# A change to a kernel

A Trainium2 kernel in raw Bass. Each change is traced through the code before it is run; then its result is given, and at the end why.

## The inputs

From the reference program:

~~~python
D_MODEL = 1024
BATCH = 1
SEQ = 512
DEPTH = 2
GLA_HEADS = 4
GLA_DK = 64
GLA_DV = 128
GLA_RANK = 16
GLA_TAU = 16.0
GLA_CHUNK = 64
DIFF_HEADS = 4
DIFF_DH = 64
DIFF_DV = 2 * DIFF_DH
Q_BLOCK = 128
A_QK = GLA_HEADS * GLA_DK
A_V = GLA_HEADS * GLA_DV
B_QK = DIFF_HEADS * 2 * DIFF_DH
B_V = DIFF_HEADS * DIFF_DV
EVEN_IN = 2 * A_QK + 2 * A_V + GLA_RANK + 2 * B_QK + B_V
EVEN_MIX = A_V + B_V
DIL_PATTERNS = ((128, 1), (512, 4), (2048, 16))
DIL_GROUPS = 3
DIL_HEADS = 4
DIL_DH = 128
ODD_IN = DIL_GROUPS * 3 * DIL_HEADS * DIL_DH
ODD_MIX = DIL_HEADS * DIL_DH
D_FF = 2816
CONV_W = 3
EPS = 1e-6
N_EVEN = (DEPTH + 1) // 2
N_ODD = DEPTH // 2
GRID_W = 64
CTX_LEN = 256
HEAD_DIM = 64
ATTN_WIDTH = D_MODEL // 2
N_Q_HEADS = ATTN_WIDTH // HEAD_DIM
N_KV_HEADS = 2
Q_GROUP = N_Q_HEADS // N_KV_HEADS
KV_WIDTH = N_KV_HEADS * HEAD_DIM
ATTN_SCALE = HEAD_DIM ** -0.5
ROPE_THETA = 10000.0
POOL_WINDOWS = (2, 4, 8, 16)
POOL_WIDTH = D_MODEL - ATTN_WIDTH
CHUNK = 128
N_MOD = 9
def setup_inputs(seed=0):
    out = dict(first_inputs(seed))
    for name, value in second_inputs(seed + 1).items():
        if name != "x":
            out[name + "_2"] = value
    return out
def setup_inputs(seed=0):
    import zlib
    import numpy as np
    out = dict(_drawn_inputs(seed))
    spreads = {}
    factors = {'norm_ffn': 2.999,
     'ev_b_a': 2.961,
     'ev_gla_gain': 6.311,
     'ev_dq_gain': 4.566,
     'ev_dk_gain': 4.969,
     'ev_lq1': 6.184,
     'ev_lk1': 8.0,
     'ev_diff_gain': 4.793,
     'od_q_gain': 8.0,
     'od_k_gain': 8.0,
     'ffn_conv_b': 6.192,
     'ctx_2': 8.0,
     'c_ctx_2': 4.253,
     'b_mod_2': 5.589,
     'norm_g_2': 3.245,
     'qk_norm_g_2': 8.0,
     'pool_scale_2': 8.0,
     'v_norm_g_2': 21.575,
     'b_sp_2': 31.081,
     'ev_lq2': 8.0,
     'ev_lk2': 8.0}
    for name, (base, spread) in spreads.items():
        noise = np.random.default_rng([zlib.crc32(name.encode()), seed]).standard_normal(out[name].shape)
        drawn = base * np.exp(spread * noise) if base else spread * noise
        out[name] = __import__('jax').numpy.asarray(drawn.astype(out[name].dtype))
    for name, factor in factors.items():
        out[name] = (out[name] * factor).astype(out[name].dtype)
    return out
~~~

## The kernel

This version passes the check below. Parts that the changes do not touch are left out, as marked.

~~~python
from contextlib import ExitStack
import numpy as np
import concourse.bass as bass
from concourse import mybir
F32 = mybir.dt.float32
F32R = mybir.dt.float32r
U32 = mybir.dt.uint32
ALU = mybir.AluOpType
ACT = mybir.ActivationFunctionType
AX_X = mybir.AxisListType.X
P = 128
D = 1024
# ... lines 13 to 15 left out
CTX = 256
FF = 2816
FC = FF // P
SLAB = 2048
WPOOL = 512
# ... lines 21 to 39 left out
NSLAB = _n
# ... lines 41 to 47 left out
EXTRA = {}
for _name, (_last, _i, _next) in HALVED.items():
    assert PLAN[_next][0] == PLAN[_last][0] + _i + 4
    for _j in range(2):
        EXTRA[PLAN[_next][0] + _j] = _j
# ... lines 53 to 61 left out
def pool_part(s):
    first, count = PLAN["ctx_ffn"]
    return WPOOL // 2 if first <= s < first + count else WPOOL
# ... lines 65 to 75 left out
SUMS = {n: [(c, 0, S) for c in range(4)] + [(c, a, a + HS) for a in (0, HS) for c in range(4, 8)] if n in HALVED
        else [(c, 0, TOKENS[n]) for c in range(8)] for n in NORM}
UNITS = {n: [(c, a, a + HS) for a in range(0, TOKENS[n], HS) for c in range(8)] for n in NORM}
# ... lines 79 to 126 left out
class Run:
    def __init__(self, name, r, first, end):
        self.name, self.r = name, r
        self.c0, self.n = first, end - first
# ... lines 131 to 135 left out
    def chunk(self, k):
        return self.c0 + k - self.k0
# ... lines 138 to 160 left out
for _name in SEVEN:
    for _a, _b in SEVEN_RUNS:
        RUNS.append(Run(_name, len(RUNS), _a, _b))
        RUNS[-1].base = _n
        assert RUNS[-1].k0 % 2 == 1
# ... lines 166 to 183 left out
assert sorted(MOD_ORDER) == list(range(NBLOCK))
def build(nc, w_rank, stream, mod_stream, c_rows, params, xT, ctxT, keep, k_even, k_odd, k_a, w_a2, pool_w, w_spT, b_sp, out):
    def ts(i, n):
        return bass.ts(i, n)
    with ExitStack() as es:
        def sb(name, shape, dt=F32):
            return es.enter_context(nc.sbuf_tensor(name, shape, dt))
        def sem(name):
            return es.enter_context(nc.semaphore(name))
# ... lines 193 to 201 left out
        raw = sb("raw", [P, 2, SLAB])
        whi = sb("whi", [P, 2, SLAB], F32R)
        wlo = sb("wlo", [P, 2, SLAB], F32R)
        stg_r, sq_r = scope([("stg_r", [P, 2, S], F32R), ("sq_r", [P, 2, S], F32R)])
        stg = sb("stg", [P, 2, S])
# ... lines 207 to 224 left out
        _, mid_hi, mid_lo, sg, cg, cv = scope([
            ("below_mid", [P, PAD_MID]), ("mid_hi", [P, 2, 8, S], F32R), ("mid_lo", [P, 2, 8, S], F32R), ("sg", [P, 2, S]),
# ... lines 227 to 233 left out
        fhi, flo = [v[:].rearrange("p s n -> p (s n)") for v in (whi, wlo)]
# ... lines 235 to 238 left out
        def raw_a2(s):
            return raw[:, s % 2, R_A12:R_A12 + 1024].rearrange("p (b n) -> p b n", b=2)
        h_ctx = mid_lo[:, 1]
        stgh = stg[:].rearrange("p b (h n) -> p (b h) n", n=HS)
# ... lines 243 to 269 left out
        pairs = [es.enter_context(nc.psum_tensor(f"banks{i}", [P, 2, 512], F32)) for i in range(4)]
        flat = [p_[:].rearrange("p b n -> p (b n)") for p_ in pairs]
        bank = [pairs[i // 2][:, i % 2, :] for i in range(8)]
        acc = [[bank[0], bank[1]], [bank[2], bank[3]]]
        aux = bank[4:8]
        raw_loaded = [sem("raw_loaded0"), sem("raw_loaded1")]
        whi_done = sem("whi_done")
# ... lines 277 to 282 stand in the diff
        hi_done = sem("hi_done")
        lo_done = sem("lo_done")
        x_written = sem("x_written")
        x_loaded = [sem(f"x_loaded{c}") for c in range(DC)]
        par_loaded = sem("par_loaded")
        stage_loaded = sem("stage_loaded")
        sq_ready = sem("sq_ready")
# ... lines 290 to 358 left out
        def sq_hi(n, T=S):
            return stg_r[:, n % 2, 0:T]
        def sq_lo(n, T=S):
# ... lines 362 to 379 left out
        def w_hi(s):
            return xhi[:, EXTRA[s]] if s in EXTRA else whi[:, s % 2]
        def w_lo(s):
            return xlo[:, EXTRA[s]] if s in EXTRA else wlo[:, s % 2]
# ... lines 384 to 396 left out
        def mid_of(c):
            i = c if c < 12 else c - 8 if c < 16 else c - 16
            return (mid_hi[:, 0, i], mid_lo[:, 0, i]) if i < 8 else (mx_hi[:, i - 8], mx_lo[:, i - 8])
# ... lines 400 to 415 left out
        def _(sp):
            sp.dma_start(raw[:, 0, 0:NRANK], w_rank).then_inc(raw_loaded[0], 16)
            sp.dma_start(raw[:, 1, 0:HW], stream[0][:, 0:HW]).then_inc(raw_first, 16)
            for c in range(DC):
                sp.dma_start(x[:, c, :], xT[c * P:(c + 1) * P, :]).then_inc(x_loaded[c], 16)
                if c == 0:
                    sp.dma_start(raw[:, 1, HW:], stream[0][:, HW:]).then_inc(raw_loaded[1], 16)
            def load(s, slot, at):
                sp.wait_ge(wlo_done, s - 1)
                sp.wait_ge(wlo_pool_done, s - 1)
                sp.dma_start(raw[:, slot, :], at).then_inc(raw_loaded[slot], 16)
            def loads(a, b):
                with sp.Fori(0, (b - a) // 2) as i:
                    for j in range(2):
                        load(a + j + 2 * i, (a + j) % 2,
                             stream[bass.ds(a - 1 + j + 2 * i, 1), :, :].rearrange("a p n -> (a p) n"))
# ... lines 432 to 437 left out
            loads(first, NSLAB)
# ... lines 439 to 443 left out
        def _(pe):
            mm = nc.tensor.matmul
            def slab_split(s):
                pe.wait_ge(whi_done, s + 1)
                pe.wait_ge(wlo_done, s + 1)
                pe.wait_ge(wlo_pool_done, s + 1)
            def w_tile(w, slot, kc, j, n=P):
                return w[:, slot, kc * 256 + j * P:kc * 256 + j * P + n]
# ... lines 452 to 455 left out
            def half_out(s, kc, K, js, a_hi, a_lo, at, order=None):
                h, lo = w_hi(s), w_lo(s)
# ... lines 458 to 463 left out
            def unit_ready(norm, u):
                pe.wait_ge(hi_done, SPLIT[norm][0] + u + 1)
                pe.wait_ge(lo_done, SPLIT[norm][0] + u + 1)
            def stat(norm, k):
                cnt = len(SUMS[norm]) - 1
                a, b = (0, TOKENS[norm]) if norm not in HALVED else (k * HS, k * HS + HS)
                pe.wait_ge(sum_done, SUM_AT[norm] + (7 if norm in HALVED and k == 0 else cnt))
# ... lines 471 to 473 left out
            def first_pair(norm):
# ... lines 475 to 483 left out
                for i in range(2):
# ... lines 485 to 488 left out
                    last.then_inc(slab_done, 1)
            def halved(norm, a_hi, a_lo, K, split0, after={}):
# ... lines 491 to 499 left out
                for i in (2, 3):
                    s = s0 + i
                    for j in range(2):
                        for kc in range(K):
                            w = slice(kc * 256 + j * P, kc * 256 + (j + 1) * P)
                            last = three(aux[i][:, j * HS:j * HS + HS], w_hi(s)[:, w], w_lo(s)[:, w],
                                         a_hi[:, kc, HS:], a_lo[:, kc, HS:], kc == 0, kc == K - 1)
                    last.then_inc(slab_done, 1)
# ... lines 508 to 510 left out
            def slab_out(s, slot, a_hi, a_lo, K, T, js=(0, 1), split0=None, after={}, banks=None):
                slab_split(s)
                for kc in range(K):
                    if split0 is not None:
                        pe.wait_ge(hi_done, split0 + kc + 1)
                        pe.wait_ge(lo_done, split0 + kc + 1)
                    for j in js:
                        o = (banks or acc[slot])[j][:, 0:T]
                        hi, lo = w_tile(whi, slot, kc, j), w_tile(wlo, slot, kc, j)
                        if T == CTX:
                            both = acc[slot][j][:]
# ... lines 522 to 525 left out
                            elif kc == 0:
# ... lines 527 to 535 left out
                    if kc == K - 1:
                        last.then_inc(slab_done, 1)
                    if kc in after:
                        after[kc]()
            def slab_tokens(s, slot, tiles, col0=0, ncol=256, after={}):
                slab_split(s)
                for i, tok in enumerate(tiles):
                    o = acc[slot][i // 2][:, 256 * (i % 2):256 * (i % 2) + ncol]
                    for kc in range(DC):
                        w_h = whi[:, slot, kc * 256 + col0:kc * 256 + col0 + ncol]
                        w_l = wlo[:, slot, kc * 256 + col0:kc * 256 + col0 + ncol]
# ... lines 547 to 550 left out
                    if i == len(tiles) - 1:
                        last.then_inc(slab_done, 1)
                    if i in after:
                        after[i]()
            def slab_pair(s, tiles, after={}, between=None, norm=None):
                for part in range(2):
                    if part == 0:
                        slab_split(s)
                    for i, tok in enumerate(tiles):
# ... lines 560 to 563 left out
                        o, slot = pair_bank(s, i), (s + part) % 2
                        for k in range(4):
                            kc = 4 * part + k
                            w_h, w_l = whi[:, slot, k * S:k * S + S], wlo[:, slot, k * S:k * S + S]
# ... lines 568 to 573 left out
                        if i == 3:
                            last.then_inc(slab_done, 1)
# ... lines 576 to 618 left out
            def down_slab(s, chunks, split0=None, js=(0, 1)):
                slab_split(s)
                for kc, c in enumerate(chunks):
                    if split0 is not None:
                        pe.wait_ge(hi_done, split0 + c + 1)
                        pe.wait_ge(lo_done, split0 + c + 1)
# ... lines 625 to 628 left out
                last.then_inc(slab_done, 1)
# ... lines 630 to 642 left out
            def seven_products(run):
# ... lines 644 to 652 left out
                for k in run.slabs():
# ... lines 654 to 673 left out
                    product(W_W, *h_block(1, 1), r1, False, True).then_inc(slab_done, 1)
# ... lines 675 to 744 left out
            def query_step(kc):
                for j in range(2):
                    w = slice(kc * 256 + j * P, kc * 256 + j * P + P)
                    last = three(acc[(s + 1) % 2][j], whi[:, (s + 1) % 2, w], wlo[:, (s + 1) % 2, w], u_hi[:, kc, :],
# ... lines 749 to 760 left out
            last.then_inc(slab_done, 1)
# ... lines 762 to 768 left out
            last.then_inc(slab_done, 1)
# ... lines 770 to 929 left out
            slot = s % 2
            for kc in range(DC):
                pe.wait_ge(hc_hi_done, kc + 1)
                pe.wait_ge(hc_lo_done, kc + 1)
                for j in range(2):
                    last = three(acc[slot][j][:, 0:CTX], w_tile(whi, slot, kc, j), w_tile(wlo, slot, kc, j),
                                 hc_hi[:, kc, :], hc_lo[:, kc, :], kc == 0, kc == 7)
            last.then_inc(slab_done, 1)
# ... lines 938 to 989 left out
            for p in range(16):
                if p == 0:
                    pass
                elif p < 15:
# ... lines 994 to 1035 left out
        def _(act):
# ... lines 1037 to 1039 left out
                ins.then_inc(act_step, 1)
                act.wait_ge(act_step, step[0])
            A = nc.scalar.activation
            def split_next(s, i2=0, halves=(0, 1)):
                if s + 2 < NSLAB:
                    mid, end = columns_of(s + 2)
                    act.wait_ge(raw_loaded[s % 2], 16 * ((s + 2) // 2 + 1) + 8 * i2)
# ... lines 1047 to 1052 stand in the diff
                c, a, b = SUMS[norm][k]
                x_ready(act, norm, c, first_half=(a == 0 and b == HS and norm in HALVED))
                if k == 0:
                    if STAT_AT[norm]:
                        act.wait_ge(stat_done, STAT_AT[norm])
                    dst = ss[:, a:b]
                else:
                    if k >= 3:
                        act.wait_ge(sum_done, SUM_AT[norm] + k - 2)
                    dst = sq[:, k % 2, a:b]
                A(dst, res[TOKENS[norm]][:, c, a:b], ACT.Square).then_inc(sq_ready, 1)
# ... lines 1064 to 1069 stand in the diff
                                                             name=nc.get_next_instruction_name(),
                                                             engine=mybir.EngineType.Activation))
            def inv_rms(src, tmp, dst):
                link(A(tmp, src, ACT.Ln, bias=par[:, PC["eps"]:PC["eps"] + 1]))
                return A(dst, tmp, ACT.Exp, scale=-0.5)
            def inverse(name, k=0):
                a, b = (0, TOKENS[name]) if name not in HALVED else (k * HS, k * HS + HS)
# ... lines 1077 to 1081 left out
            def unit_hi(norm, u):
# ... lines 1083 to 1089 left out
                if shift is None:
                    A(dst, y, ACT.Copy).then_inc(hi_done, 1)
                else:
                    A(dst, y, ACT.Identity, bias=shift).then_inc(hi_done, 1)
            def halved(norm, then=None):
# ... lines 1095 to 1099 left out
                split_extra(s0 + 4)
# ... lines 1101 to 1103 left out
                if norm == "cffn1":
                    square(norm, 6)
                    square(norm, 7)
                    split_extra(s0 + 5)
                else:
                    split_extra(s0 + 5)
# ... lines 1110 to 1126 left out
            def split_hi(n, dst, T=S):
                act.wait_ge(stg_ready, n + 1)
                A(dst, stg[:, n % 2, 0:T], ACT.Copy).then_inc(hi_done, 1)
# ... lines 1130 to 1142 left out
            def head_step(name, i, s, srcs):
# ... lines 1144 to 1147 left out
                act.wait_ge(whi_done, s + 3)
# ... lines 1149 to 1153 left out
            def head_norm(name, srcs, ready):
                n0 = HN[name][0]
                cnt = len(srcs)
                for i in range(cnt + 2):
                    if i < cnt:
# ... lines 1159 to 1162 left out
                hn_count[0] = n0 + cnt
            def mod_load(m, used, i2, per):
# ... lines 1165 to 1167 left out
                else:
                    src = mod_stream[bass.ds(m + per * i2, 1), :, :].rearrange("a p n -> (a p) n")
                act.dma_start(mraw[:, m % 2], src).then_inc(mod_loaded[m % 2], 16)
            def ffn(name, kind, T, layer, middle=None, early=None, each=None):
                s0, n0 = slab_of(name), SPLIT[name][0]
                def chunk(s, slot, c, i2, n, dst):
                    b = n % 2
                    g, v = acc[slot][0][:, 0:T], acc[slot][1][:, 0:T]
# ... lines 1176 to 1178 left out
                    act.wait_ge(slab_done, s + 1 + i2)
                    if kind == "conv":
# ... lines 1181 to 1183 left out
                        A(cg[:, b, 0:T], g, ACT.Identity, scale=par[:, bass.ds(wc + 2 * 2 * FC + c + i2, 1)],
                          bias=par[:, bass.ds(bc + c + i2, 1)]).then_inc(center_done, 1)
                        A(cv[:, b, 0:T], v, ACT.Identity, scale=par[:, bass.ds(wc + 2 * 2 * FC + FC + c + i2, 1)],
                          bias=par[:, bass.ds(bc + FC + c + i2, 1)]).then_inc(center_done, 1)
# ... lines 1188 to 1201 left out
                    A(dst, stg[:, b, 0:T], ACT.Copy).then_inc(hi_done, 1)
# ... lines 1203 to 1207 left out
                def up(s, c0, cnt, slot_mid, between=None):
                    assert (n0 + c0) % 2 == 0
                    silu_table()
                    for j in range(2):
                        chunk(s + j, (s + j) % 2, c0 + j, 0, n0 + c0 + j, mid_hi[:, slot_mid, j, 0:T])
                    if between:
                        between()
                    with act.Fori(0, cnt // 2 - 1) as i:
                        silu_table()
                        for j in range(2):
                            chunk(s + 2 + j, (s + j) % 2, c0 + 2 + j, 2 * i, n0 + c0 + 2 + j,
                                  mid_hi[:, slot_mid, bass.ds(2 * i + 2 + j, 1), 0:T])
# ... lines 1220 to 1240 left out
            def run_first(run):
                k = run.k0
                act.wait_ge(slab_done, k - 1)
                act.wait_ge(raw_loaded[k % 2], 16 * (k // 2 + 1))
                A(fhi[:, W_A21:W_A21 + 512], raw[:, k % 2, R_A21:R_A21 + 512], ACT.Copy).then_inc(str_hi, 1)
# ... lines 1246 to 1248 left out
                A(fhi[:, W_A22:W_A22 + 512], raw[:, k % 2, R_A22:R_A22 + 512], ACT.Copy).then_inc(str_first_hi, 1)
            def run_second(run):
                k = run.k0
                act.wait_ge(slab_done, k)
                A(fhi[:, W_X:W_X + 512], xy[:, 0], ACT.Copy).then_inc(str_hi, 1)
                A(fhi[:, W_A12:W_A12 + 512], raw[:, k % 2, R_A12:R_A12 + 512], ACT.Copy).then_inc(whi_half, 1)
                act.wait_ge(wlo_pool_done, k + 1)
                A(fhi[:, W_W:W_W + 512], zw[:, 1], ACT.Copy).then_inc(whi_done, 1)
# ... lines 1257 to 1263 left out
            def next_split(s):
                if s + 2 in RUN_AT:
                    run_first(RUN_AT[s + 2])
                elif s + 1 in RUN_AT:
# ... lines 1268 to 1270 left out
            def ffn_seven(name):
                s0, n0 = slab_of(name), SPLIT[name][0]
                runs = [r for r in RUNS if r.name == name]
                def mid_high(c):
                    act.wait_ge(stg_ready, n0 + c + 1)
                    A(mid_of(c)[0], stg[:, (n0 + c) % 2, :], ACT.Copy).then_inc(hi_done, 1)
# ... lines 1277 to 1279 left out
                def normal(c):
                    s, n = s0 + slab_of_chunk(c), n0 + c
                    act.wait_ge(slab_done, s + 1)
# ... lines 1283 to 1289 left out
                def seven(run, k):
                    c = run.chunk(k)
                    n, last = n0 + c, k == run.e
                    if not last:
                        act.wait_ge(str_prod, run.product(k, "Q1"))
                        act.wait_ge(raw_loaded[(k + 1) % 2], 16 * ((k + 1) // 2 + 1))
                        A(fhi[:, W_A21:W_A21 + 512], raw[:, (k + 1) % 2, R_A21:R_A21 + 512], ACT.Copy).then_inc(str_hi, 1)
# ... lines 1297 to 1306 left out
                    if not last:
                        act.wait_ge(str_sum, run.sums(k + 1, "Z"))
                        A(fhi[:, W_Z:W_Z + 512], zw[:, 0], ACT.Copy).then_inc(str_hi, 1)
                        act.wait_ge(str_prod, run.product(k, "Q5"))
                        A(whi[:, :, W_X:W_X + 512], xy, ACT.Copy).then_inc(str_hi, 1)
                    else:
                        mid, end = columns_of(k + 1)
# ... lines 1314 to 1319 stand in the diff
                    A(sg[:, n % 2, 0:HS], c21, ACT.Silu).then_inc(str_silu, 1)
                    if not last:
                        take_a(run, k + 1)
                        act.wait_ge(str_prod, run.product(k, "Q4"))
                        A(whi[:, :, W_A12:W_A12 + 512], raw_a2(k + 1), ACT.Copy).then_inc(whi_half, 1)
                    act.wait_ge(slab_done, k + 1)
                    A(sg[:, n % 2, HS:], acc[k % 2][0][:, 0:HS], ACT.Silu).then_inc(silu_done, 1)
                    if not last:
                        act.wait_ge(wlo_pool_done, k + 2)
                        A(fhi[:, W_W:W_W + 512], zw[:, 1], ACT.Copy).then_inc(whi_done, 1)
# ... lines 1330 to 1332 left out
                for c in range(runs[0].c0):
# ... lines 1334 to 1378 left out
            def take(name, i, dst, w=S):
                s = slab_of(name, i)
                act.wait_ge(slab_done, s + 1)
# ... lines 1382 to 1387 left out
            A(whi[:, 0, 0:NRANK], raw[:, 0, 0:NRANK], ACT.Copy).then_inc(whi_done, 1)
            act.wait_ge(raw_first, 16)
            A(whi[:, 1, 0:HW], raw[:, 1, 0:HW], ACT.Copy).then_inc(whi_first, 1)
            act.wait_ge(gain_loaded, 16)
            def scaled_hi(c):
                x_ready(act, "mix0", c)
                A(u_hi[:, c, :], x[:, c, :], ACT.Copy, scale=norm_scale("mix0", c)).then_inc(u_hi_done, 1)
            scaled_hi(0)
            act.wait_ge(raw_loaded[1], 16)
            A(whi[:, 1, HW:], raw[:, 1, HW:], ACT.Copy).then_inc(whi_done, 1)
# ... lines 1398 to 1417 left out
            def gla_pair(p):
# ... lines 1419 to 1422 left out
                link(A(gt[:, 1, :], gt[:, 0, :], ACT.Exp, scale=-1.0))
# ... lines 1424 to 1426 left out
                A(gt[:, 0, :], gb[:, p, :], ACT.Exp, scale=1.0 / 16)
                A(gt[:, 1, :], gb[:, p, :], ACT.Exp, scale=-1.0 / 16)
                A(decay[:, p, :], gb[:, p, 63:S:64], ACT.Exp, scale=1.0 / 16)
                act.wait_ge(gla["b"], 2 * p + 2)
                A(gt[:, 3, :], gt[:, 2, :], ACT.Exp, scale=1.0 / 16).then_inc(gla["lastdiff"], 1)
            def pair_out(s, dst0, dst2):
                act.wait_ge(pair_half, PAIRS.index(s) + 1)
                A(dst0, pair_bank(s, 0), ACT.Copy).then_inc(pair_act, 1)
                act.wait_ge(slab_done, s + 2)
# ... lines 1436 to 1444 left out
            for i in range(2):
                s = slab_of("even_in", 5 + i)
                act.wait_ge(slab_done, s + 1)
# ... lines 1448 to 1489 left out
            act.wait_ge(slab_done, slab_of("odd_in0"))
            act.dma_start(ko[:], k_odd).then_inc(stage_loaded, 16)
            for ps in range(2):
# ... lines 1493 to 1512 left out
                act.wait_ge(slab_done, s + 1)
# ... lines 1514 to 1517 left out
                def odd_hi(j):
                    act.wait_ge(stg_ready, SPLIT["odd"][0] + j + 1)
                    A(h_hi[:, j, :], oo[:, j, :], ACT.Copy).then_inc(hi_done, 1)
# ... lines 1521 to 1558 left out
            act.wait_ge(slab_done, slab_of("a_in"))
# ... lines 1560 to 1583 left out
            act.wait_ge(slab_done, slab_of("ctx_kv") + 1)
# ... lines 1585 to 1611 left out
            act.wait_ge(slab_done, slab_of("a_in2") + 1)
# ... lines 1613 to 1634 left out
            def c_u(i):
                s = slab_of("c_in", i if i < 2 else i + 4)
                act.wait_ge(slab_done, s + 1)
# ... lines 1638 to 1644 left out
            for i in range(2):
                s = slab_of("c_in", 2 + 2 * i)
                split_next(s)
                for t in range(TT):
                    if t == 0:
                        act.wait_ge(pair_half, PAIRS.index(s) + 1)
                    if t == 2:
                        act.wait_ge(slab_done, s + 2)
# ... lines 1653 to 1657 left out
            act.wait_ge(whi_done, slab_of("c_in", 5) + 3)
# ... lines 1659 to 1663 left out
            A(vss[:, 8:12], vss[:, 4:8], ACT.Exp, scale=-0.5).then_inc(cmix["rs"], 1)
            act.wait_ge(cmix["rs"], 1)
            for t in range(2):
                A(vt[:, t, :], vt[:, t, :], ACT.Copy, scale=vss[:, 8 + t:9 + t]).then_inc(cmix["v"], 1)
            c_u(2)
            s = slab_of("c_in", 7)
            act.wait_ge(slab_done, s + 1)
            def c_hi(j):
                act.wait_ge(stg_ready, SPLIT["c"][0] + j + 1)
                A(h_hi[:, j, :], u[:, j, :], ACT.Copy).then_inc(hi_done, 1)
# ... lines 1674 to 1685 left out
        def _(dve):
# ... lines 1687 to 1692 left out
            def split_next(s, i2=0, halves=(0, 1)):
                if s + 2 < NSLAB:
                    mid, end = columns_of(s + 2)
                    if 0 in halves and pool_part(s) < mid:
                        dve.wait_ge(whi_half, s + 1 + i2)
                        dve.wait_ge(slab_done, s + 1 + i2)
# ... lines 1699 to 1702 left out
                    dve.wait_ge(whi_done, s + 3 + i2)
# ... lines 1704 to 1706 left out
            def stg_free(n):
                if n >= 2:
                    dve.wait_ge(hi_done, n - 1)
                    dve.wait_ge(lo_done, n - 1)
            def split_extra(s):
                dve.wait_ge(whi_half, s - 1)
                V.tensor_tensor(w_lo(s)[:, WPOOL:HW], raw[:, s % 2, WPOOL:HW], w_hi(s)[:, WPOOL:HW].bitcast(F32),
                                ALU.subtract)
                dve.wait_ge(whi_done, s + 1)
                V.tensor_tensor(w_lo(s)[:, HW:], raw[:, s % 2, HW:], w_hi(s)[:, HW:].bitcast(F32),
                                ALU.subtract).then_inc(wlo_done, 1)
            def add_square(norm, k):
# ... lines 1719 to 1722 left out
                V.tensor_tensor(ss[:, a:b], ss[:, a:b], sq[:, k % 2, a:b], ALU.add).then_inc(sum_done, 1)
            def unit_y(norm, u):
# ... lines 1725 to 1729 left out
                if free > 0:
                    dve.wait_ge(hi_done, free)
                    dve.wait_ge(lo_done, free)
# ... lines 1733 to 1736 left out
            def unit_lo(norm, u):
                c, a, b = UNITS[norm][u]
                dve.wait_ge(hi_done, SPLIT[norm][0] + u + 1)
# ... lines 1740 to 1743 left out
                if shift is None:
                    V.tensor_tensor(dst, y, hi, ALU.subtract).then_inc(lo_done, 1)
                else:
                    V.scalar_tensor_tensor(out=dst, in0=y, scalar=shift, in1=hi, op0=ALU.add, op1=ALU.subtract)\
                        .then_inc(lo_done, 1)
            def units(norm):
                cnt = len(UNITS[norm])
# ... lines 1751 to 1755 left out
            def residual_half(s, r, gate, first_half, order):
                if first_half:
                    dve.wait_ge(half_done, order)
                else:
                    dve.wait_ge(slab_done, s + 1)
# ... lines 1761 to 1808 left out
            def residual(s, r, T, gate):
                i = s[1]
                split = next_split if r[0] in SEVEN else split_next
                dve.wait_ge(slab_done, s[0] + i + 1)
                for j in range(2):
                    if j and s[0] + i == NSLAB - 1:
                        dve.wait_ge(slab_done, NSLAB + 1)
# ... lines 1816 to 1832 left out
            def sum_xy(run, k):
                r = raw[:, k % 2]
                dve.wait_ge(raw_loaded[k % 2], 16 * (k // 2 + 1))
                V.tensor_tensor(xy, r[:, R_A11:R_A11 + 512].unsqueeze(1).to_broadcast([P, 2, 512]), r.rearrange("p (b n) -> p b n", b=2)[:, :, R_A12:R_A12 + 512],
                                ALU.add).then_inc(str_sum, 1)
            def sum_z(run, k):
                dve.wait_ge(str_sum, run.sums(k, "XY"))
                V.tensor_tensor(zw[:, 0], xy[:, 0], raw[:, k % 2, R_A21:R_A21 + 512], ALU.add).then_inc(str_sum, 1)
            def sum_w(run, k):
                dve.wait_ge(str_sum, run.sums(k, "Z"))
                V.tensor_tensor(zw[:, 1], zw[:, 0], raw[:, k % 2, R_A22:R_A22 + 512], ALU.add).then_inc(wlo_pool_done, 1)
            def run_first(run):
# ... lines 1845 to 1850 left out
                w_low(W_A21, raw[:, k % 2, R_A21:R_A21 + 512]).then_inc(str_lo, 1)
                sum_z(run, k)
                dve.wait_ge(wlo_pool_done, k)
# ... lines 1854 to 1860 left out
            def run_second(run):
# ... lines 1862 to 1864 left out
                dve.wait_ge(whi_half, k - 1)
                w_low(W_A12, raw[:, k % 2, R_A12:R_A12 + 512]).then_inc(wlo_done, 1)
                dve.wait_ge(whi_done, k + 1)
# ... lines 1868 to 1875 left out
            def ffn_seven(name, gate, early=None):
# ... lines 1877 to 1913 left out
                def free(n):
                    dve.wait_ge(hi_done, n - 1)
                    dve.wait_ge(lo_done, n - 1)
                def normal(c):
# ... lines 1918 to 1920 left out
                    V.tensor_tensor(stg[:, n % 2, :], sg[:, n % 2, :], acc[s % 2][1], ALU.mult).then_inc(stg_ready, 1)
# ... lines 1922 to 1928 left out
                def mid_low(c):
                    dve.wait_ge(hi_done, n0 + c + 1)
                    dve.wait_ge(lo_done, n0 + c)
                    V.tensor_tensor(mid_of(c)[1], stg[:, (n0 + c) % 2, :], mid_of(c)[0].bitcast(F32), ALU.subtract)\
                        .then_inc(lo_done, 1)
                def seven(run, k):
# ... lines 1935 to 1938 left out
                    if not last:
                        sum_xy(run, k + 1)
                        dve.wait_ge(str_hi, run.hi(k + 1, "A21"))
                        w_low(W_A21, raw[:, (k + 1) % 2, R_A21:R_A21 + 512]).then_inc(str_lo, 1)
# ... lines 1943 to 1949 left out
                    V.tensor_tensor(c21, aux[k % 2][:, 0:HS], copy_a, ALU.add).then_inc(str_block, 1)
# ... lines 1951 to 1968 left out
                    if not last:
                        dve.wait_ge(whi_half, k)
                        w_low_two(W_A12, raw_a2(k + 1)).then_inc(wlo_done, 1)
                    dve.wait_ge(silu_done, SILU_CH[name] + c + 1)
                    V.tensor_tensor(stg[:, n % 2, HS:], sg[:, n % 2, HS:], c12, ALU.mult).then_inc(stg_ready, 1)
                    if not last:
                        dve.wait_ge(whi_done, k + 2)
# ... lines 1976 to 2017 left out
            def ffn(name, kind, T, layer, gate, middle=None, early=None, each=None):
                s0, n0 = slab_of(name), SPLIT[name][0]
                def chunk(s, slot, c, i2, n):
                    b = n % 2
                    g, v = acc[slot][0], acc[slot][1]
                    if kind == "conv":
                        wc = PC["conv_w"] + layer * 3 * 2 * FC
                        k0 = CONV_CH[name] + c
                        for h, (buf, ps) in enumerate(((cg, g), (cv, v))):
                            dve.wait_ge(center_done, 2 * k0 + h + 1 + 2 * i2)
                            for tap, sh in ((1, 1), (0, 2)):
                                if sh == 2:
                                    dve.wait_ge(tap_done, 4 * k0 + 2 * h + 1 + 4 * i2)
                                V.scalar_tensor_tensor(
                                    out=buf[:, b, sh:T], in0=ps[:, 0:T - sh],
                                    scalar=par[:, bass.ds(wc + tap * 2 * FC + h * FC + c + i2, 1)],
                                    in1=buf[:, b, sh:T], op0=ALU.mult, op1=ALU.add).then_inc(tap_done, 1)
# ... lines 2035 to 2037 left out
                    elif T == CTX:
                        dve.wait_ge(slab_done, s + 1 + i2)
# ... lines 2040 to 2047 left out
                    dve.wait_ge(hi_done, n - 1 + i2)
                    dve.wait_ge(lo_done, n - 1 + i2)
                    V.tensor_tensor(stg[:, b, 0:T], sg[:, b, 0:T], right, ALU.mult).then_inc(stg_ready, 1)
# ... lines 2051 to 2104 left out
            def head_norm(name, srcs, gain):
                cnt = len(srcs)
# ... lines 2107 to 2158 left out
            def take(name, i, dst, w=S):
                s = slab_of(name, i)
                dve.wait_ge(slab_done, s + 1)
# ... lines 2162 to 2172 left out
            dve.wait_ge(whi_done, 1)
# ... lines 2174 to 2185 left out
            dve.wait_ge(whi_done, 2)
# ... lines 2187 to 2212 left out
            def scaled_out(i, dst):
                s = slab_of("even_in", i)
                dve.wait_ge(slab_done, s + 1)
# ... lines 2216 to 2249 left out
            def pair_out(s, dst1, dst3):
                dve.wait_ge(pair_half, PAIRS.index(s) + 1)
                V.tensor_copy(dst1, pair_bank(s, 1)).then_inc(pair_dve, 1)
                dve.wait_ge(slab_done, s + 2)
# ... lines 2254 to 2330 left out
            def diff_lo(j):
                dve.wait_ge(hi_done, n0 + 5 + j)
                V.tensor_tensor(h_lo[:, 4 + j, :], stg[:, (n0 + j) % 2, :], h_hi[:, 4 + j, :].bitcast(F32),
                                ALU.subtract).then_inc(lo_done, 1)
            for j in range(4):
# ... lines 2336 to 2339 left out
                V.tensor_copy(stg[:, (n0 + 4 + j) % 2, :], bq[:, j, :]).then_inc(stg_ready, 1)
# ... lines 2341 to 2346 left out
            for ps in range(2):
# ... lines 2348 to 2377 left out
                dve.wait_ge(slab_done, s + 1)
# ... lines 2379 to 2381 left out
                def odd_lo(j):
                    dve.wait_ge(hi_done, SPLIT["odd"][0] + j + 1)
                    V.tensor_tensor(h_lo[:, j, :], oo[:, j, :], h_hi[:, j, :].bitcast(F32), ALU.subtract)\
                        .then_inc(lo_done, 1)
# ... lines 2386 to 2406 left out
            def m00_units(k):
                for u in m00_units_at(k):
# ... lines 2409 to 2418 left out
                    V.scalar_tensor_tensor(out=h_lo[:, c, a:b], in0=y, scalar=norm_shift("m00", c),
                                           in1=h_hi[:, c, a:b].bitcast(F32), op0=ALU.add, op1=ALU.subtract)\
                        .then_inc(m00_lo, 1)
            def ctx1_norm():
                dve.wait_ge(rstd_ready, STAT_AT["ctx1"] + 1)
                for c in range(8):
                    link(V.scalar_tensor_tensor(out=cx[:, c, :], in0=cx[:, c, :], scalar=norm_scale("ctx1", c),
                                                in1=rstd[:, RSTD_SLOT["ctx1"], 0:CTX], op0=ALU.mult, op1=ALU.mult))
                    V.tensor_scalar(cx[:, c, :], cx[:, c, :], norm_shift("ctx1", c), None, ALU.add)\
# ... lines 2428 to 2437 left out
            def rotary(i):
# ... lines 2439 to 2444 left out
                V.tensor_tensor(t_, rot[:, 0, :], rot[:, 1, :], ALU.add).then_inc(rope["done"], 1)
# ... lines 2446 to 2491 left out
            def a_take(j):
# ... lines 2493 to 2495 left out
                V.tensor_copy(stg[:, (n0 + k) % 2, :], aux[3][:]).then_inc(stg_ready, 1)
            def pool_out(g):
# ... lines 2498 to 2500 left out
                V.tensor_scalar(stg[:, (n0 + 3 + g) % 2, :], acc[g // 2][g % 2][:], par[:, pc:pc + 1], None, ALU.mult)\
# ... lines 2502 to 2554 left out
            def c_gate(g):
                dve.wait_ge(cmix["mixed"], g + 1)
                src = aux[g % 4][:].rearrange("p (t n) -> p t n", n=P)
                V.scalar_tensor_tensor(out=sv[:, g % 2, :].rearrange("p (t n) -> p t n", n=P), in0=src,
                                       scalar=par[:, vn + g:vn + g + 1],
                                       in1=bsp[:, g:g + 1, :].to_broadcast([P, TT, P]), op0=ALU.mult, op1=ALU.add)\
# ... lines 2561 to 2565 left out
            def c_lo(j):
                dve.wait_ge(hi_done, n0 + j + 1)
                V.tensor_tensor(h_lo[:, j, :], u[:, j, :], h_hi[:, j, :].bitcast(F32), ALU.subtract).then_inc(lo_done, 1)
# ... lines 2569 to 2579 left out
            ffn_seven("ffn11", 6)
            last_round("ffn11", S, 6)
        @block.gpsimd
        def _(pool):
            G = nc.gpsimd
            step = [0]
            def link(ins):
# ... lines 2587 to 2619 stand in the diff
                    pool.wait_ge(hi_done, n + 1)
                    G.tensor_tensor(h_lo[:, c, 0:T], stg[:, n % 2, 0:T], h_hi[:, c, 0:T].bitcast(F32), ALU.subtract)\
                        .then_inc(lo_done, 1)
# ... lines 2623 to 2639 stand in the diff
                up(s0 + 20, 16, 6, 0)
                splits(s0 + 26, 4)
                splits(s0 + 30, 4)
            def ffn_seven(name):
                s0, n0 = slab_of(name), SPLIT[name][0]
                runs = [r for r in RUNS if r.name == name]
# ... lines 2646 to 2652 stand in the diff
                        .then_inc(lo_done, 1)
                for s in range(s0, s0 + 30):
                    split_after(s)
                    if s < runs[0].k0:
                        mid_low(s - s0)
                splits(s0 + 30, 4)
            pool.wait_ge(whi_done, 1)
            G.tensor_tensor(wlo[:, 0, HR:NRANK], raw[:, 0, HR:NRANK], whi[:, 0, HR:NRANK].bitcast(F32), ALU.subtract)\
                .then_inc(wlo_pool_done, 1)
            pool.wait_ge(whi_done, 2)
# ... lines 2663 to 2668 stand in the diff
            for j in range(4):
                if j == 0:
                    pool.wait_ge(hn["out"], HN["gla"][0] + 4)
                if j >= 2:
                    pool.wait_ge(hi_done, n0 + j - 1)
                    pool.wait_ge(lo_done, n0 + j - 1)
                G.tensor_tensor(stg[:, (n0 + j) % 2, :], gt[:, j, :], sag[:, j, :], ALU.mult).then_inc(stg_ready, 1)
# ... lines 2676 to 2678 left out
            splits(slab_of("even_in", 12), 1)
            splits(slab_of("even_out"), 4)
            ffn("conv0", S)
            splits(slab_of("odd_in0"), 18)
            splits(slab_of("odd_out"), 4)
# ... lines 2684 to 2686 left out
            splits(slab_of("a_in"), 5)
# ... lines 2688 to 2690 left out
            for g, win in enumerate(POOL_WINDOWS):
                src, k, bufs = pp[:, g, :], 1, [pa, pb]
                while k < win:
                    dst, a = bufs[0][:], 2 * k - 1
                    link(G.tensor_tensor(dst[:, a:W], src[:, a:W], src[:, a - k:W - k], ALU.add))
                    src, k, bufs = dst, 2 * k, bufs[::-1]
                off = 8 + win // 2 - 1
                link(G.tensor_tensor(pd[:, g, :], src[:, off:off + S], ka[:, KA_CNT + g * S:KA_CNT + (g + 1) * S],
                                     ALU.mult))
                G.tensor_tensor(pd[:, g, :], pd[:, g, :], pp[:, g, 8:8 + S], ALU.subtract).then_inc(poolm["diff"], 1)
            split_h("a")
            splits(slab_of("a_in2"), 1)
            splits(slab_of("a_out"), 4)
            ffn_seven("ffn01")
            ffn_seven("ffn10")
            splits(slab_of("c_in"), 8)
            splits(slab_of("c_out"), 4)
# ... lines 2708 to 2744 left out
def weight_stream(i):
# ... lines 2746 to 2772 left out
    assert len(s) == NSLAB - 1
# ... lines 2774 to 2863 left out
~~~

## The check

Each version is built for the chip and then run in the instruction-level simulator with its race detector on. The run must end, and the outputs must be finite and agree with the reference within bounds. A version can fail by a data race, a semaphore race, a deadlock, NaN or inf, wrong values, a read of memory that it has not written, or a refusal by the build. The simulator fills memory that was never written with NaN and refuses most reads of bytes that still belong to an earlier tile. The race detector takes semaphore waits and drains, with what follows from them, as order. Queue order serves between TensorE's matmuls and transposes, except in the row-tile case below; on another engine it does not order a compute instruction's write after an earlier compute instruction's read, whatever the distance. It also counts as data races, when nothing orders them, two engines on one PSUM bank and 32-partition quadrant, reads included; two matmuls from different row tiles of one tiling mode into one bank and quadrant; and two Pool instructions in which different Q7 cores both read or both write the same 16 partitions, the cores being counted from each operand's start partition. A wait on an engine's compute instruction covers its earlier compute instructions. Most reads of SBUF or PSUM bytes last written under another tensor's name are refused, padding included.

## Change 1, to the kernel above

~~~diff
--- before.py
+++ after.py
@@ -277,6 +277,7 @@
         whi_half = sem("whi_half")
         wlo_done = sem("wlo_done")
         wlo_pool_done = sem("wlo_pool_done")
+        wlo_added = sem("wlo_added")
         slab_done = sem("slab_done")
         half_done = sem("half_done")
         stg_ready = sem("stg_ready")
@@ -1047,6 +1048,8 @@
                     act.wait_ge(slab_done, s + 1 + i2)
                     if 0 in halves:
                         A(whi[:, s % 2, 0:mid], raw[:, s % 2, 0:mid], ACT.Copy).then_inc(whi_half, 1)
+                        wd = pool_part(s)
+                        A(wlo[:, s % 2, 0:wd], raw[:, s % 2, 0:wd], ACT.Copy, scale=-1.0)
                     if 1 in halves:
                         A(whi[:, s % 2, mid:end], raw[:, s % 2, mid:end], ACT.Copy).then_inc(whi_done, 1)
             def square(norm, k):
@@ -1064,6 +1067,7 @@
             def split_extra(s):
                 act.wait_ge(raw_loaded[s % 2], 16 * (s // 2 + 1))
                 A(w_hi(s)[:, 0:HW], raw[:, s % 2, 0:HW], ACT.Copy).then_inc(whi_half, 1)
+                A(w_lo(s)[:, 0:WPOOL], raw[:, s % 2, 0:WPOOL], ACT.Copy, scale=-1.0)
                 A(w_hi(s)[:, HW:], raw[:, s % 2, HW:], ACT.Copy).then_inc(whi_done, 1)
             def load_ln_exp():
                 act.add_instruction(mybir.InstLoadActFuncSet(act_func_set_id=LN_EXP_SET,
@@ -1314,6 +1318,8 @@
                         act.wait_ge(str_prod, run.product(k, "Q2"))
                         act.wait_ge(raw_loaded[(k + 1) % 2], 16 * ((k + 1) // 2 + 1))
                         A(whi[:, (k + 1) % 2, 0:mid], raw[:, (k + 1) % 2, 0:mid], ACT.Copy).then_inc(whi_half, 1)
+                        wd = pool_part(k)
+                        A(wlo[:, (k + 1) % 2, 0:wd], raw[:, (k + 1) % 2, 0:wd], ACT.Copy, scale=-1.0)
                         A(whi[:, (k + 1) % 2, mid:end], raw[:, (k + 1) % 2, mid:end], ACT.Copy).then_inc(whi_done, 1)
                     act.wait_ge(str_block, run.block(k, "C21"))
                     act.wait_ge(stg_ready, n - 1)
@@ -2587,33 +2593,26 @@
                 step[0] += 1
                 ins.then_inc(pool_step, 1)
                 pool.wait_ge(pool_step, step[0])
-            def split_w(slot, half_at, done_at, wd):
-                pool.wait_ge(whi_half, half_at)
-                pool.wait_ge(slab_done, done_at)
-                G.tensor_tensor(wlo[:, slot, 0:wd], raw[:, slot, 0:wd], whi[:, slot, 0:wd].bitcast(F32), ALU.subtract)\
-                    .then_inc(wlo_pool_done, 1)
+            added = [0]
+            def add_raw(s, dst, wd):
+                pool.wait_ge(whi_done, s + 1)
+                pool.dma_start(dst[:, 0:wd], raw[:, s % 2, 0:wd], accum_op=ALU.add).then_inc(wlo_added, 16)
+                added[0] += 1
+            def raw_added():
+                pool.wait_ge(wlo_added, 16 * added[0])
+                G.sem_inc(wlo_pool_done, 1)
+            def split_w(s):
+                add_raw(s, wlo[:, s % 2], pool_part(s - 2))
+                raw_added()
             def split_extra(s):
-                pool.wait_ge(whi_half, s - 1)
-                G.tensor_tensor(w_lo(s)[:, 0:WPOOL], raw[:, s % 2, 0:WPOOL], w_hi(s)[:, 0:WPOOL].bitcast(F32),
-                                ALU.subtract).then_inc(wlo_pool_done, 1)
+                add_raw(s, w_lo(s), WPOOL)
+                raw_added()
             def splits(s0, n):
-                if s0 + n - 1 + 2 in EXTRA:
-                    n -= 2
-                    assert s0 + n + 2 in EXTRA
-                    splits(s0, n)
-                    for s in range(s0 + n + 2, s0 + n + 4):
-                        split_extra(s)
-                    return
-                loop = max(0, min(n, NSLAB - 2 - s0)) // 2
-                if loop > 1:
-                    with pool.Fori(0, loop) as i:
-                        for j in range(2):
-                            split_w((s0 + j) % 2, s0 + j + 1 + 2 * i, s0 + j + 1 + 2 * i, pool_part(s0))
-                else:
-                    loop = 0
-                for s in range(s0 + 2 * loop, s0 + n):
-                    if s + 2 < NSLAB:
-                        split_w(s % 2, s + 1, s + 1, pool_part(s))
+                for s in range(s0, s0 + n):
+                    if s + 2 in EXTRA:
+                        split_extra(s + 2)
+                    elif s + 2 < NSLAB:
+                        split_w(s + 2)
             def split_h(name, T=S, first=0, count=8):
                 for c in range(first, first + count):
                     n = SPLIT[name][0] + c
@@ -2623,17 +2622,16 @@
             def ffn(name, T):
                 s0, n0 = slab_of(name), SPLIT[name][0]
                 def up(s, c0, cnt, slot_mid):
-                    with pool.Fori(0, cnt // 2) as i:
-                        for j in range(2):
-                            split_w((s + j) % 2, s + j + 1 + 2 * i, s + j + 1 + 2 * i, pool_part(s0))
-                            pool.wait_ge(hi_done, n0 + c0 + j + 1 + 2 * i)
-                            dst = mid_lo[:, slot_mid, bass.ds(2 * i + j, 1), 0:T]
-                            if T == CTX:
-                                dst = mid_hi[:, slot_mid, bass.ds(2 * i + j, 1), T:]
-                            G.tensor_tensor(dst,
-                                            stg[:, (n0 + c0 + j) % 2, 0:T].unsqueeze(1),
-                                            mid_hi[:, slot_mid, bass.ds(2 * i + j, 1), 0:T].bitcast(F32),
-                                            ALU.subtract).then_inc(lo_done, 1)
+                    for i in range(cnt):
+                        k = s + i + 2
+                        add_raw(k, wlo[:, k % 2], pool_part(s0))
+                        pool.wait_ge(hi_done, n0 + c0 + i + 1)
+                        dst = mid_lo[:, slot_mid, i, 0:T]
+                        if T == CTX:
+                            dst = mid_hi[:, slot_mid, i, T:]
+                        G.tensor_tensor(dst, stg[:, (n0 + c0 + i) % 2, 0:T], mid_hi[:, slot_mid, i, 0:T].bitcast(F32),
+                                        ALU.subtract).then_inc(lo_done, 1)
+                        raw_added()
                 up(s0, 0, 8, 0)
                 up(s0 + 8, 8, 8, 1)
                 splits(s0 + 16, 4)
@@ -2646,7 +2644,7 @@
                 in_run = {k for r in runs for k in r.slabs()}
                 def split_after(s):
                     if s + 2 < NSLAB and s + 2 not in in_run:
-                        split_w(s % 2, s + 1, s + 1, pool_part(s0))
+                        split_w(s + 2)
                 def mid_low(c):
                     pool.wait_ge(hi_done, n0 + c + 1)
                     G.tensor_tensor(mid_of(c)[1], stg[:, (n0 + c) % 2, :], mid_of(c)[0].bitcast(F32), ALU.subtract)\
@@ -2663,6 +2661,7 @@
             at = slice(HW, HW + WPOOL)
             G.tensor_tensor(wlo[:, 1, at], raw[:, 1, at], whi[:, 1, at].bitcast(F32), ALU.subtract)\
                 .then_inc(wlo_pool_done, 1)
+            pool.wait_ge(wlo_pool_done, 2)
             splits(slab_of("even_in"), 12)
             projections_taken(pool, "even_in")
             n0 = SPLIT["even"][0]
~~~

### Trace

1. The hunks in order.
   - Hunk 1 adds semaphore `wlo_added`.
   - Hunk 2 (ACT `split_next`) adds an ACT write of `wlo[:, s % 2, 0:wd]` = `raw * -1`, with `wd = pool_part(s)`.
   - Hunk 3 (ACT `split_extra`) adds the same for `w_lo(s)[:, 0:WPOOL]`.
   - Hunk 4 (last slab of a seven run) adds the same for slot `(k + 1) % 2`.
   - Hunk 5 (Pool) replaces the subtraction by `add_raw` (accumulating DMA, `wlo_added` +16) and `raw_added` (wait, then `G.sem_inc(wlo_pool_done, 1)`). It also unrolls `splits`.
   - Hunk 6 unrolls `ffn.up`, placing the low activation part between `add_raw` and `raw_added`.
   - Hunk 7 makes `split_after` call `split_w(s + 2)`.
   - Hunk 8 adds `pool.wait_ge(wlo_pool_done, 2)`.

2. `wlo_added` is raised only in `add_raw`, by 16 per DMA. `raw_added` waits for `16 * added[0]`: 16 after the first, 32 after the second. In `splits` and `split_after` the wait follows at once. In `up` one `tensor_tensor` stands between, but no second DMA. So one DMA at most is in flight on this semaphore. The Trainium skill's page on DMA says that only the full increment means that all data landed, and that two DMAs sharing a semaphore can fill each other's count. Here that cannot happen. The unrolled Python loops are what make the Python counter correct, since no `Fori` now encloses `add_raw`.

3. Algebra: ACT stores -round(raw) in an F32R tile, the mirror of `whi`, which comes from `ACT.Copy` of the same columns. The add gives raw - round(raw), the old low part. Does the sign break the rounding? Rounding to nearest is symmetric, and multiplying by -1.0 is exact.

4. Is the DMA legal? It is issued from Pool, with F32 source, F32R destination and an accumulate. The skill's DMA page places both cast and accumulate on SWDGE only, and says a float32r destination always casts. Pool satisfies both. Does the cast come before or after the add? If `raw` were rounded before adding, the low part of these columns would become 0. The Trainium skill does not state the order for a combined cast and accumulate. This stays a value risk. The shapes agree: `dst[:, 0:wd]` and `raw[:, s % 2, 0:wd]` are both `[128, 512]`, or `[128, 256]` in ctx_ffn. Each destination element is named once, and partitions come from dim 0.

5. Is ACT's write ordered before the DMA? In `split_next(0)`, for slab 2: ACT waits `slab_done` 1, writes `whi` half one (`whi_half`), writes `wlo[:, 0, 0:512]`, then writes `whi` half two (`whi_done` 3). Pool's `split_w(2)` waits `whi_done, s + 1` = 3. A wait on an ACT instruction covers its earlier ones, so the negated write is complete. With separate calls for `halves`, half 0 must precede half 1 on ACT, and the same count covers it. In `split_extra` the negated write also stands between the two increments. It closes on `pool.wait_ge(whi_done, s + 1)`.

6. Is ACT's write safe against old users of `wlo`? PE reads slab s in slot `s % 2` and raises `slab_done`. ACT waits `slab_done, s + 1 + i2` before writing for s+2. The earlier DMA into that slot was waited on by PE in `slab_split` through `wlo_pool_done`, whose increment follows the DMA wait. Middle trip: slab 20 goes to slot 0 after `slab_done` 19, so slab 18 is done. DVE's columns start at `pool_part(s)` by its guard `pool_part(s) < mid`; its exact operand line is left out.

7. Does the reload of `raw` wait for the new readers? SP's `load(s)` waits `wlo_done` and `wlo_pool_done` at s - 1, meaning slabs 0 to s-2. For s = 4 the count 3 includes slab 2. Its increment comes only after the DMA has landed, so its source reads are over. ACT's new read of `raw` precedes `whi_done` 3, on which Pool waited. It closes.

8. Does `G.sem_inc` outrun earlier Pool increments of the same semaphore? The first two increments hang on `tensor_tensor` instructions. The skill's PSUM page warns that a sequencer increment does not wait for prior engine work. The new `pool.wait_ge(wlo_pool_done, 2)` makes both visible before the first `sem_inc`. In `up`, `raw_added` may fire before the low part's `tensor_tensor` ends, but PE's consumption of activations has its own `lo_done` waits in `slab_out`.

9. DVE also raises `wlo_pool_done` in `sum_w`. Entering a run, line 1852's `dve.wait_ge(wlo_pool_done, k)` orders slab k0-1's increment before it. Inside, ACT waits `wlo_pool_done, k + 2` before `whi_done` of slab k+1. After the run, Pool handles e+1 at s = e-1 and waits `whi_done` e+2. ACT's increment for e+1 lies behind the one for slab e, hence behind DVE's increment for e. Two increments cannot satisfy one wait out of order.

10. The transition slab e+1: ACT waits `str_prod` Q2 of slab e, then writes both `whi` and `wlo` in slot `(e + 1) % 2`. The old Pool write waited `whi_half` e, raised by that same ACT write, and `slab_done` e, which means slab e-1. So the new write comes after the same Q2 point. Could the products after Q2 still read that part of `flo`? The offsets `W_*` are left out, yet the old write to the same low columns had no guard beyond Q2 either; it rests on the same layout. Width: ACT uses `pool_part(k)` = 512, Pool `pool_part(k - 1)` = 512, since neither slab is in ctx_ffn.

11. Widths elsewhere: `splits` gives `pool_part(s)` per slab, matching ACT's argument s. In `up`, `pool_part(s0)` is 256 for the whole of ctx_ffn and 512 otherwise. At the boundary, slab s0 of ctx_ffn was split with `pool_part(s0 - 2)` = 512 on both sides.

12. Extra slabs: the old recursion peeled the last two into `split_extra`; the new test `s + 2 in EXTRA` picks the same slabs in the same order. ACT's write to `xlo` now happens where it already wrote `xhi`. Is the memory under `xlo` free then? Its scope is left out. DVE and Pool formerly wrote `xlo` once `whi_half` from that ACT point had arrived, so only earlier accesses that no wait of ACT covers, its own included, could be newly exposed. The printed lines do not show such an access.

13. Deadlock: Pool now waits for `whi_done` where `whi_half` sufficed. In `up`, chunk i's low part waits for slab s+i+2's second half. ACT's next chunk needs `stg_ready`, and DVE waits `lo_done, n - 1`, the parts up to two chunks back. Those need only ACT splits already issued, so no cycle closes. In `split_extra` and at the run end the second half follows directly. Split `halves` calls are left out; DVE already waits `whi_done, s + 3` in order there.

14. Removed waits: `slab_done` in `split_w` is implied by `whi_done`, since ACT waits `slab_done` first. The slices in `up` are static: `mid_lo[:, slot_mid, i, 0:T]`, with i from 0 to 7, is in bounds; both remaining operands are `[128, T]`.

15. Weighing: no race, count error or cycle appears in the printed lines. The riskiest access is the accumulating DMA over ACT's negated copy; `pool.wait_ge(whi_done, s + 1)` orders it and `raw_added` publishes it. The remaining doubt is the arithmetic of an F32 to F32R accumulate, which would show as wrong values, and the unseen aliasing of `xlo`. The forecast is that it passes.

Verdict before the run: it passes the check (chance of passing: 66 in 100).

### Result

The version passed the check. It also gave the right result on a Trainium2 chip.

## Why change 1 passed

A near version failed with a semaphore race:

~~~text
SemaphoreRace: Pool (I-32472) increments semaphore 105:wlo_pool_done from 2 to 3 and is not ordered after SP (I-33765)'s wait for it >= 2, which can be met by Pool (I-32468) (incremented it to 2) and also by this update: on hardware the wait may pass after either.
~~~

From that version to this one:

~~~diff
--- before.py
+++ after.py
@@ -2662,4 +2662,5 @@
             G.tensor_tensor(wlo[:, 1, at], raw[:, 1, at], whi[:, 1, at].bitcast(F32), ALU.subtract)\
                 .then_inc(wlo_pool_done, 1)
+            pool.wait_ge(wlo_pool_done, 2)
             splits(slab_of("even_in"), 12)
             projections_taken(pool, "even_in")
~~~

The easiest break is at the handover of `wlo_pool_done` from compute increments to the bare `G.sem_inc(wlo_pool_done, 1)`. Its first two increments ride on `G.tensor_tensor` instructions; from the third on, Pool raises it separately, in `raw_added` (inside the seven-product runs DVE's `sum_w` raises it). The skill's PSUM page says that a sequencer-only increment waits for earlier engine instructions to be dispatched, not to complete. The wait on `wlo_added` in `raw_added` orders only the DMA.

The near version lacks only `pool.wait_ge(wlo_pool_done, 2)`. Its message names Pool I-32468, which takes the count to 2, Pool I-32472, which takes it from 2 to 3, and SP I-33765's wait for at least 2. That wait is likely `sp.wait_ge(wlo_pool_done, s - 1)` with s = 3. Nothing ordered the third increment behind the second or behind that wait, so either could satisfy the wait. SP could then reload `raw` slot 1 while the second subtraction still reads it (this outcome was not run). With the added line, Pool issues nothing further until the count is 2, so only the second increment can meet that wait. The deciding rule comes from the message, supported by that page.

The new data path holds too: `pool.wait_ge(whi_done, s + 1)` puts the accumulating DMA after ACT's negated copy, and `raw_added` publishes the sum only after the full 16.

The trace in hindsight. Step 8 decided it: it named the sequencer-increment hazard and the line that closes it. Step 15 nevertheless ranked the accumulating DMA as the riskiest access. Step 9 is false in "line 1852's `dve.wait_ge(wlo_pool_done, k)`": counting from the omitted 1845 to 1850, `w_low` is 1851, `sum_z` is 1852 and the wait is 1853. Its ordering argument stands. Step 10 rested on unprinted `W_*` offsets, step 12 on the unprinted scope of `xlo`, step 13 partly on left-out `halves` calls. The pass settles these for the simulator. Step 4's doubt about the cast and add order is settled as to values: simulator and chip both gave right results.

To carry over. When increments of one semaphore move from Pool compute instructions to a separate `sem_inc`, check that a wait for the last compute increment or an explicit drain stands before the first separate one, or that the separate one is ordered after every wait that the compute increments are to meet, because another engine's wait may otherwise be met by either.
